# A change to a kernel

A Trainium2 kernel in Tile. Each change is traced through the code before it is run; then its result is given, and at the end why.

## The inputs

From the reference program:

~~~python
D_MODEL = 1024
BATCH = 1
SEQ = 1024
DEPTH = 1
HEAD_DIM = 64
NA_HEADS = 8
NA_WIDTH = NA_HEADS * HEAD_DIM
NA_KH = 8
NA_KW = 16
GRID_W = 64
SWA_Q_HEADS = 8
SWA_KV_HEADS = 2
SWA_WIDTH = SWA_Q_HEADS * HEAD_DIM
SWA_KV_WIDTH = SWA_KV_HEADS * HEAD_DIM
SWA_WINDOW = 128
SWA_BLOCK = 128
ROPE_THETA = 10000.0
MIX_WIDTH = NA_WIDTH + SWA_WIDTH
LN_EPS = 1e-5
MASK_VALUE = -1e30
SECTION_WIDTHS = (NA_WIDTH, NA_WIDTH, NA_WIDTH, NA_WIDTH, SWA_WIDTH, SWA_KV_WIDTH, SWA_KV_WIDTH, SWA_WIDTH)
IN_WIDTH = sum(SECTION_WIDTHS)
SPLIT_POINTS = tuple(sum(SECTION_WIDTHS[:i + 1]) for i in range(len(SECTION_WIDTHS) - 1))
DEEPNORM_ALPHA = (2.0 * DEPTH) ** 0.25
DEEPNORM_BETA = (8.0 * DEPTH) ** -0.25
kernel_name = "hymba_natten_swa_deepnorm_encoder"
_drawn_inputs = setup_inputs
def setup_inputs(seed: int = 0) -> dict:
    key = jax.random.key(seed)
    k_x, k_in, k_rpb, k_sink, k_out, k_g, k_b = jax.random.split(key, 7)
    x = jax.random.normal(k_x, (BATCH, SEQ, D_MODEL), jnp.float32)
    col_scale = jnp.concatenate([
        jnp.ones((2 * NA_WIDTH,), jnp.float32),
        jnp.full((NA_WIDTH,), DEEPNORM_BETA, jnp.float32),
        jnp.ones((NA_WIDTH + SWA_WIDTH + SWA_KV_WIDTH,), jnp.float32),
        jnp.full((SWA_KV_WIDTH,), DEEPNORM_BETA, jnp.float32),
        jnp.ones((SWA_WIDTH,), jnp.float32),
    ])
    w_in = jax.random.normal(k_in, (DEPTH, D_MODEL, IN_WIDTH), jnp.float32) * (D_MODEL ** -0.5) * col_scale
    rel_pos_bias = 0.02 * jax.random.normal(k_rpb, (DEPTH, NA_HEADS, 2 * NA_KH - 1, 2 * NA_KW - 1), jnp.float32)
    sink_logits = 0.5 * jax.random.normal(k_sink, (DEPTH, SWA_Q_HEADS), jnp.float32)
    w_out = jax.random.normal(k_out, (DEPTH, MIX_WIDTH, D_MODEL), jnp.float32) * (MIX_WIDTH ** -0.5) * DEEPNORM_BETA
    ln_gain = 1.0 + 0.02 * jax.random.normal(k_g, (DEPTH, D_MODEL), jnp.float32)
    ln_bias = 0.02 * jax.random.normal(k_b, (DEPTH, D_MODEL), jnp.float32)
    return {"x": x, "w_in": w_in, "rel_pos_bias": rel_pos_bias, "sink_logits": sink_logits,
            "w_out": w_out, "ln_gain": ln_gain, "ln_bias": ln_bias}
def setup_inputs(seed=0):
    import zlib
    import numpy as np
    out = dict(_drawn_inputs(seed))
    spreads = {}
    factors = {'rel_pos_bias': 64.0, 'sink_logits': 64.0, 'ln_gain': 7.316, 'ln_bias': 7.415}
    for name, (base, spread) in spreads.items():
        noise = np.random.default_rng([zlib.crc32(name.encode()), seed]).standard_normal(out[name].shape)
        drawn = base * np.exp(spread * noise) if base else spread * noise
        out[name] = __import__('jax').numpy.asarray(drawn.astype(out[name].dtype))
    for name, factor in factors.items():
        out[name] = (out[name] * factor).astype(out[name].dtype)
    return out
~~~

## The kernel

This version passes the check below. Parts that the changes do not touch are left out, as marked.

~~~python
from contextlib import ExitStack
import concourse.bass as bass
import concourse.tile as tile
from concourse import mybir
from concourse.masks import make_identity
F32 = mybir.dt.float32
F32R = mybir.dt.float32r
F16 = mybir.dt.float16
I32 = mybir.dt.int32
BF16 = mybir.dt.bfloat16
AF = mybir.ActivationFunctionType
ALU = mybir.AluOpType
S = 1024
D = 1024
HD = 64
GW = 64
ROWS = 16
KT = D // 128
ALPHA = 2.0 ** 0.25
EPS = 1e-5
NEG = -1e30
PSCALE = 2.0 ** 14
QSCALE = 2.0 ** -15
LTT, LPP, BP, BH, BR, ND, NA, NX, F1 = 1, 6, 2, 9, 5, 1, 1, 6, 0.2
NSPLIT, NP = 6, 2
ORDER = ["zb0", "z0", "zb1", "kb", "qb0", "z1", "qb1", "zb2", "qb2", "k0", "qb3", "zb3", "q0", "k1", "q1",
         "k2", "q2", "k3", "q3", "z2", "z3"]
NPRO = 6
NS = 21 - NPRO
ZPRO = (0, 1, 2, 5)
ZSUM = (1, 5, 13, 14)
# ... lines 32 to 41 stand in the diff
VA_STEP = [(0, 1, 1), (0, 1, 3), (1, 0, 1), (1, 0, 3)]
WO_TAG = ("wor", "wor", "raw", "raw") + ("wr",) * 5 + ("wor", "wor", "raw", "raw", "raw", "wr", "wr")
M_AT = [105, 112, 118, 120]
WO_PRE = (9, 10, 12, 13, 14, 15)
WO_POST = (7, 8)
WO_MAX = 72
EO = (4, 5, 6, 7, 0, 1, 2, 3)
LAST = ((0, 384), (384, 128))
NPE = 384
PRE_AT = (12, 20)
WO_AT = [80, 84, 88, 92, 128, 129, 130, 131]
WO_LD = [18, 22, 26, 30, 36, 39, 42, 45, 48, 112, 116, 33, 130, 130]
WIN0 = (0, 8, 24, 40)
WINW = (24, 32, 32, 24)
NROW = (11, 12)
NKEY = tuple(12 * w for w in WINW)
BOFF = (0, 23 * WINW[0], 23 * WINW[0], 23 * (WINW[0] + WINW[1]))
BTOT = 23 * (WINW[0] + WINW[1] + WINW[3])
ROPE_PERM = list(range(0, 16)) + list(range(32, 48)) + list(range(16, 32)) + list(range(48, 64))
SWAP = list(range(16, 32)) + list(range(0, 16))
def hybrid_block(ctx, tc, xT, x, wt, wv, wo, bias, sink, gain, lbias, cos, sin, bmask, out):
# ... lines 63 to 69 stand in the diff
    ps2 = ctx.enter_context(tc.tile_pool(name="ps2", bufs=2, space=PS))
    ps1 = ctx.enter_context(tc.tile_pool(name="ps1", bufs=1, space=PS))
    def bank(tag):
        bufs = {"pj": 2, "s": 4, "t": 2}[tag]
        return (ps1 if bufs == 1 else ps2).tile([128, 512], F32, tag=tag, name=f"ps_{tag}", bufs=bufs)
# ... lines 75 to 90 stand in the diff
    identf = const.tile([128, 128], F32, name="identf")
    make_identity(nc, identf)
    vb = zp.tile([128, 8, 2, 2, HD], F16, tag="zv", name="vb", bufs=1)
    vsc = const.tile([128, 1], F32, name="vsc")
    vrs = const.tile([128, 1], F32, name="vrs")
    vscb = const.tile([128, 2], F32, name="vscb")
    invt = const.tile([128, 2], F32, name="invt")
    NT = len(ORDER)
    xsc = const.tile([128, 1], F32, name="xsc")
    xrs = const.tile([128, 1], F32, name="xrs")
    NW = NPRO + 1
    wm = const.tile([128, 2 * NPRO + NS], F32, name="wm")
    wg = const.tile([128, NW], F32, name="wg")
    wsc = const.tile([128, NW], F32, name="wsc")
    inv = const.tile([128, NW], F32, name="inv")
    sg = const.tile([128, 3], F32, name="sg")
    cs = const.tile([128, 4, 128], BF16, name="cs")
    zc = const.tile([128, 4], F32, name="zc")
    zg = const.tile([128, 1], F32, name="zg")
    msc = const.tile([128, 1], F32, name="msc")
    zcol = const.tile([128, 3], F32, name="zcol")
    wom = const.tile([128, 16], F32, name="wom")
    wog = const.tile([128, 1], F32, name="wog")
    wos = const.tile([128, 1], F32, name="wos")
    oinv = const.tile([128, 1], F32, name="oinv")
    rsg = const.tile([128, 1], F32, name="rsg")
    junk = zp.tile([128, 2048], BF16, tag="ze", name="junk", bufs=1)
    ones = const.tile([128, 128], BF16, name="ones")
    bm = const.tile([128, 384], F32, name="bm")
    sk = const.tile([128, 8], F32, name="sk")
    nsk = const.tile([128, 8], F32, name="nsk")
    raws, parts, tiles = {}, {}, {}
    def stk(kind):
        if kind == "q":
            return tiles["kq"].tile([128, S], F16, tag="qs", name="qs", bufs=4)
        return tiles["kq"].tile([128, S], F16, tag="ks", name="ks", bufs=8)
# ... lines 127 to 136 left out
    def enq(eng, fn, *deps, prio=1, after=0):
        op = Op(eng, fn, deps, prio)
        if clock["step"] is not None:
            queues[eng].append(op)
        elif after:
            events.setdefault(ran[0] + after, []).append(op.emit)
# ... lines 143 to 146 left out
    def pop(eng, n, top=1, late=0):
        q = queues[eng]
        ready = [op for op in q if op.prio <= top and all(
            d.step is not None and d.step + d.lag < clock["step"] + late for d in op.deps)]
        ready = sorted(ready, key=lambda op: op.prio)[:n]
        for op in ready:
            q.remove(op)
            op.emit()
        return len(ready)
# ... lines 156 to 163 left out
    def w_load(m):
        if m < NL:
            raw = wp.tile([128, 4, 128], F32, tag="wr", name=f"wr{m}", bufs=5)
            nc.sync.dma_start(raw, wt[m // 2, m % 2])
            raws[m] = raw
    def w_split(m):
        if m >= NH:
            return
        def hi():
            h = wp.tile([128, 4, 128], F16, tag="wh", name=f"wh{m}", bufs=4)
            l = wp.tile([128, 4, 128], F16, tag="wl", name=f"wl{m}", bufs=4)
            parts[m] = (h, l)
            nc.scalar.activation(h, raws[m], AF.Copy, scale=scale)
        def lo():
            h, l = parts[m]
            raw = raws.pop(m)
            nc.gpsimd.tensor_scalar(raw, raw, scale, 1.0, op0=ALU.mult, op1=ALU.mult)
            nc.gpsimd.tensor_sub(l, raw, h)
        g = min(m // 2, NPRO)
        scale = wsc[:, g:g + 1]
        o = enq("act", hi, load_ops.get(("w", m)), prio=0.5)
        o = enq("pool", lo, o, prio=0.5)
        w_ops[m] = o
        if m + 5 < NL:
            load_ops["w", m + 5] = enq("sp", lambda: w_load(m + 5), o)
    w_ops, stk_ops, load_ops = {}, {}, {}
    scrap = wp.tile([128, S], BF16, name="scrap", bufs=1)
# ... lines 191 to 193 left out
    def w_scan(m):
        out = scrap[:, :512]
        if m // 2 in ZPRO:
            zabs.setdefault(m // 2, len(zabs))
            out = z_abs(m // 2)[:, 512 * (m % 2):512 * (m % 2) + 512]
        nc.scalar.activation(out, raws[m].rearrange("p k c -> p (k c)"), AF.Abs, accum_out=wm[:, m:m + 1])
    def z_tree(n):
        if n in zabs:
            a = z_abs(n).rearrange("p (k c) -> p k c", c=128)
            nc.vector.tensor_add(a[:, 0:4], a[:, 0:4], a[:, 4:8])
            nc.vector.tensor_add(a[:, 0:2], a[:, 0:2], a[:, 2:4])
            nc.vector.tensor_add(cs[:, zabs[n] % 4], a[:, 0], a[:, 1])
    def w_scale(n):
        g, v = wg[:, n:n + 1], inv[:, n:n + 1]
        c, m = (2 * n, 2) if n < NPRO else (2 * NPRO, NS)
        ps = bank("t")
        if n in ZPRO:
            m = 128
            nc.tensor.matmul(ps[:, :m], ones, cs[:, zabs[n] % 4], start=True, stop=True)
        else:
            nc.tensor.matmul(ps[:, :m], ones, wm.bitcast(BF16)[:, 2 * c + 1:2 * (c + m):2], start=True, stop=True)
        nc.vector.tensor_reduce(g, ps[:, :m], axis=mybir.AxisListType.X, op=ALU.max if n >= NPRO or n in ZPRO else ALU.add)
        nc.vector.tensor_scalar_max(g, g, 2.0 ** -30)
        nc.vector.tensor_scalar(v.bitcast(I32), g.bitcast(I32), 0x7F800000, None, op0=ALU.bitwise_and)
        nc.vector.tensor_scalar(wsc[:, n:n + 1].bitcast(I32), v.bitcast(I32), 0x7F800000, None, op0=ALU.bitwise_xor)
        nc.vector.tensor_scalar(v, v, xrs, 0.5, op0=ALU.mult, op1=ALU.mult)
        nk, nq = ORDER.index("kb"), ORDER.index("qb0")
        if n >= NPRO - 1:
            i = n - NPRO + 1
            nc.vector.tensor_scalar(vscb[:, i:i + 1], v, vsc, 0.5, op0=ALU.mult, op1=ALU.mult)
            nc.vector.tensor_scalar_mul(invt[:, i:i + 1], v, 0.5)
        if n == NPRO:
            for i, (a, b) in enumerate(((nk, nq), (nk, NPRO), (NPRO, NPRO))):
                nc.vector.tensor_scalar(sg[:, i:i + 1], inv[:, a:a + 1], inv[:, b:b + 1], -0.125 / QSCALE ** 2,
                                        op0=ALU.mult, op1=ALU.mult)
            nc.vector.reciprocal(rsg, sg[:, 2:3])
# ... lines 230 to 234 left out
    def split_hl(h, l, src, scaled, eng):
        def hi():
            if scaled:
                nc.scalar.activation(h(), src, AF.Copy, scale=QSCALE)
            else:
                nc.scalar.copy(h(), src)
        def lo():
            if scaled:
                nc.vector.scalar_tensor_tensor(l(), src, QSCALE, h(), op0=ALU.mult, op1=ALU.subtract)
            else:
                (nc.gpsimd if eng == "pool" else nc.vector).tensor_sub(l(), src, h())
        return hi, lo
    def split_q(p, half, src, dep=None):
        sl = slice(512 * half, 512 * half + 512)
# ... lines 249 to 251 left out
        for j in range(2):
            a, o = slice(64 * j, 64 * j + 64), slice(64 - 64 * j, 128 - 64 * j)
            hi, lo = split_hl(lambda j=j, a=a: own("q", p, j)[a, sl], lambda j=j, o=o: own("q", p, j)[o, sl],
                              src[a], dep is None, eng)
            o1 = enq("act", hi, dep, prio=prio, after=28 if dep else 0)
            ops.append(enq(eng, lo, o1, prio=prio, after=32 if dep else 0))
            stk_ops.setdefault((p, j, half), []).append(ops[-1])
        return ops
    def split_k(p, half, src, dep=None):
        sl = slice(512 * half, 512 * half + 512)
# ... lines 262 to 264 left out
        for j in range(2):
            a, o = slice(64 * j, 64 * j + 64), slice(64 - 64 * j, 128 - 64 * j)
            hi, lo = split_hl(lambda j=j, a=a: own("kh", p, j)[a, sl], lambda j=j, a=a: own("kl", p, j)[a, sl],
                              src[a], dep is None, eng)
# ... lines 269 to 273 left out
            ops.append(o2)
# ... lines 275 to 278 left out
    def rope(ps, half):
        live = clock["step"] is not None
        sl = slice(512 * half, 512 * half + 512)
        eng, mul = ("pool", nc.gpsimd) if live else ("dve", nc.vector)
        raw = tiles["ap"].tile([128, 512], F32, tag="va", name="rp_raw", bufs=6)
        sw = tiles["ap"].tile([128, 512], F32, tag="va", name="rp_sw", bufs=6)
        o1 = enq("act", lambda: nc.scalar.activation(raw, ps, AF.Copy, scale=QSCALE), prio=0)
        o2 = enq("dve", lambda: nc.vector.stream_shuffle(sw, raw, SWAP), o1, after=2)
        o3 = enq(eng, lambda: mul.tensor_mul(raw, raw, tiles["cos"][:, sl]), o2, after=3)
        o4 = enq(eng, lambda: mul.tensor_mul(sw, sw, tiles["sin"][:, sl]), o2, after=3)
        o5 = enq(eng, lambda: mul.tensor_add(raw, raw, sw), o3, o4, after=4)
        return raw, o1, o5
    def evac(name, half, ps):
        sl = slice(512 * half, 512 * half + 512)
# ... lines 293 to 295 left out
        if kind in ("kb", "qb"):
            raw, o1, o5 = rope(ps, half)
            if kind == "kb":
                split_k("b", half, raw, o5)
            else:
                split_q(f"b{p}", half, raw, o5)
# ... lines 302 to 309 left out
        if name in ORDER[:3]:
            nc.scalar.activation(zt[e][:, sl], ps, AF.Silu, scale=inv[:, n:n + 1])
            return []
        half_inv = invt[:, 0:1] if n < NPRO else invt[:, 1:2]
        o = enq("act", lambda: nc.scalar.activation(zt[e][:, sl], ps, AF.Tanh, scale=half_inv), prio=0)
        o2 = enq("dve", lambda: nc.vector.scalar_tensor_tensor(
            zt[e][:, sl], zt[e][:, sl], 1.0, ps, op0=ALU.add, op1=ALU.mult), o, prio=0)
        stk_ops.setdefault(name, []).append(o2)
# ... lines 318 to 322 left out
    def new_group():
        if len(groups) >= 2:
            need(*groups[-2])
        return bank("pj")
    def project(name):
        n = ORDER.index(name)
        w_split(2 * n + 2)
        for half in range(2):
            ps = new_group()
            for k in range(KT):
# ... lines 333 to 335 left out
                if n + 2 < NPRO and half == 0 and k == 4:
                    w_scan(2 * n + 4)
                if n + 2 < NPRO and half == 1 and k == 0:
                    w_scan(2 * n + 5)
                if half == 0 and k == 4:
                    w_split(2 * n + 3)
                if n + 2 < NPRO and half == 1 and k == 3:
                    z_tree(n + 2)
                if n + 2 < NPRO and half == 1 and k == 7:
                    w_scale(n + 2)
                for i, (a, b) in enumerate(((h, x16h), (h, x16l), (l, x16h))):
# ... lines 347 to 349 left out
                    nc.tensor.matmul(ps, a[:, k % 4, :], mv,
                                     start=(k == 0 and i == 0), stop=(k == KT - 1 and i == 2))
                    if not (k == KT - 1 and i == 2):
                        yield
            groups.append(evac(name, half, ps))
            yield
    fill = []
    def run_to(c):
        while ran[0] < c:
            pump(1)
            ran[0] += 1
            for fn in events.pop(ran[0], ()):
                fn()
    def pump(n):
        while n > 0 and fill:
            try:
                next(fill[0])
                n -= 1
            except StopIteration:
                fill.pop(0)
    WO_SEQ = [(e, a) for a in range(2) for e in EO[:4]] + [(e, a) for e in EO[4:] for a in range(2)]
    wo_raw = {}
    def wo_scan(n):
        nc.scalar.activation(scrap[:, :512], wo_raw[n], AF.Abs, accum_out=wom[:, n:n + 1])
    ordered = ExitStack()
    with ExitStack() as vctx:
        vp = vctx.enter_context(tc.tile_pool(name="vp", bufs=2))
        vw = vctx.enter_context(tc.tile_pool(name="vw", bufs=1))
        wvh, wvl = [], []
        warm = vp.tile([128, 128], F16, name="warm", bufs=1)
        nc.vector.memset(warm, 0.0)
        ps = bank("t")
# ... lines 382 to 405 stand in the diff
                nc.scalar.copy(h[:, a:b], raw[:, a:b])
                yield
            for a, b in zip(cuts, cuts[1:]):
                nc.vector.tensor_sub(l[:, a:b], raw[:, a:b], h[:, a:b].bitcast(F32))
                yield
        def interleave(*gens):
# ... lines 412 to 534 stand in the diff
            ps = bank("s")
            nc.tensor.transpose(ps[:, :128], vg.to_broadcast([128, 128]), identf)
            nc.vector.tensor_reduce(vg, ps[:, :128], axis=AXX, op=ALU.max)
            nc.vector.tensor_scalar_max(vg, vg, 2.0 ** -60)
            nc.vector.tensor_scalar(vsc.bitcast(I32), vg.bitcast(I32), 0x7F800000, None, op0=ALU.bitwise_and)
            nc.vector.tensor_scalar_mul(vsc, vsc, 2.0 ** -14)
            nc.vector.reciprocal(vrs, vsc)
            nc.vector.tensor_scalar_mul(vsc, vsc, 1.0 / PSCALE)
        vts = {}
        def v_part(t):
            if t > 0:
                vt, v3 = vts.pop(t - 1)
                nc.vector.scalar_tensor_tensor(vt[:, :, 1, :], v3, vrs, vt[:, :, 0, :], op0=ALU.mult, op1=ALU.subtract)
                nc.vector.tensor_copy(vb[:, t - 1], vt[:, 8:10])
                nc.sync.dma_start(
# ... lines 550 to 556 stand in the diff
        sums = {}
        def sum_load(j):
            if j < NS:
                i = SUMS[j]
                sums[i] = big_tile(f"ws{i}", (128, 2, 4, 128), F32)
                nc.sync.dma_start(sums[i], wt[NPRO + i].rearrange("h p k c -> p h k c"))
        zps = {}
        def z_sum(n):
            zps[n] = bank("t")
            nc.tensor.matmul(zps[n][:, :128], ones, cs[:, zabs[n] % 4], start=True, stop=True)
        def z_max(n):
            j = ZSUM.index(n - NPRO)
            nc.vector.tensor_reduce(zc[:, j:j + 1], zps.pop(n)[:, :128], axis=AXX, op=ALU.max)
        def sum_w(j):
            i = SUMS[j]
            t, c = sums[i].rearrange("p h k c -> p (h k c)"), 2 * NPRO + i
            if i >= NS - NR:
                for h in range(2):
                    raws[2 * (NPRO + i) + h] = sums[i][:, h]
            if i in DSUM:
                nc.vector.tensor_reduce(wm[:, c:c + 1], t, axis=AXX, op=ALU.add, apply_absolute_value=True)
            elif i in ZSUM:
                n = NPRO + i
                zabs[n] = len(zabs)
                nc.scalar.activation(z_abs(n), t, AF.Abs, accum_out=wm[:, c:c + 1])
                if i == ZSUM[-1]:
                    at(ran[0] + 70, z_tree, n)
                else:
                    for d, fn in ((23, z_tree), (47, z_sum), (51, z_max)):
                        at(ran[0] + d, fn, n)
            else:
                nc.scalar.activation(scrap, t, AF.Abs, accum_out=wm[:, c:c + 1])
            sum_load(j + 4)
        def at(c, fn, *a):
            events.setdefault(c, []).append(lambda: fn(*a))
        def m_scale(i):
# ... lines 593 to 595 left out
            elif i == 1:
                z_max(n)
                nc.vector.tensor_reduce(zg, zc, axis=AXX, op=ALU.max)
            elif i in (2, 3):
                for n in ZPRO[2 * i - 4:2 * i - 2]:
                    nc.vector.tensor_max(zg, zg, wg[:, n:n + 1])
            elif i == 4:
                nc.vector.tensor_scalar_max(zg, zg, 2.0 ** -30)
                nc.vector.tensor_mul(zg, zg, gm)
            elif i == 5:
                nc.vector.tensor_mul(zg, zg, vg)
                nc.vector.tensor_scalar_mul(zg, zg, 2.0 ** 13 / 60000.0)
            elif i == 6:
                nc.vector.reciprocal(msc, zg)
                nc.vector.tensor_mul(zcol[:, 0:1], vsc, msc)
            elif i == 7:
# ... lines 612 to 619 left out
        def wo_pre(i):
            wo_scan(WO_PRE[i])
            wo_raw.pop(WO_PRE[i])
# ... lines 623 to 632 left out
        for i in range(NS):
            at(14 + 14 * i, sum_w, i)
        at(219, w_scale, NPRO)
        fill.extend(project(n) for n in ORDER[:NPRO])
        run_to(100)
    rawp = ctx.enter_context(tc.tile_pool(name="rawp", bufs=3, reuse_waits="tile"))
    actx = ExitStack()
    tiles["kq"] = actx.enter_context(tc.tile_pool(name="kq", bufs=4, reuse_waits="tile"))
    ap = actx.enter_context(tc.tile_pool(name="ap", bufs=3, reuse_waits="tile"))
# ... lines 642 to 647 left out
    def gather_v(p, b):
        w = WINW[b]
        t = ap.tile([128, 4, 256], F16, tag="va", name=f"va{p}_{b}", bufs=6)
# ... lines 651 to 653 left out
    def unit_list():
        us = []
        for p in range(4):
            for j in range(2):
                for i in range(8):
                    us.append(("b", p, j, i, i % 2 == 1))
        for p in range(4):
            for j in range(2):
                for b in range(4):
                    for half in range(2):
                        us.append(("a", p, j, (b, half), half == 1))
        return us
    units = unit_list()
    split = [ap.tile([128, 3, 2, 128], F16, name=f"split{i}", bufs=1) for i in range(NSPLIT)]
# ... lines 668 to 682 left out
    def stage_load(u, i):
        g, p, j, t, _ = u
        n, _c = geom(u)
        if g == "a":
            b, half = t
            if half == 0 and b != 2:
# ... lines 689 to 695 left out
                op = enq("pool", lambda: nc.gpsimd.tensor_scalar(bv, bv, rsg, -1.0, op0=ALU.mult, op1=ALU.mult),
# ... lines 697 to 700 left out
    def stage_qk(u):
        g, p, j, t, _ = u
        n, _c = geom(u)
        ps = bank("s")
        m, end = n, 384
        if g == "a":
# ... lines 707 to 711 left out
            bias_t, op = st.pop((u, "b"))
            need(op)
            init = 3e38
        else:
# ... lines 716 to 721 left out
            init = nsk[:, h:h + 1]
# ... lines 723 to 726 left out
        if g == "b" and t < 2:
            nc.vector.tensor_copy(s0[:, 384:385], nsk[:, h:h + 1])
        elif units.index(u) == 64:
# ... lines 730 to 732 left out
        nc.vector.tensor_tensor_reduce(sn[:, :m], ps[:, :m], bias_t, sg[:, c:c + 1], init,
                                       op0=ALU.add, op1=ALU.min, accum_out=nm)
# ... lines 735 to 737 left out
    def stage_exp(u):
        n, _c = geom(u)
        m = n + 1 if u[0] == "b" else n
        sn, nm = st.pop((u, "sn")), st.pop((u, "nm"))
        pt = st.pop((u, "ps"))
# ... lines 743 to 747 left out
        nc.scalar.activation(pt[:, :m], sn[:, :m], AF.Exp, bias=nm, scale=-1.0, accum_out=sm[:, k:k + 1])
        st[u, "p"] = pt
    def stage_tr(u):
        g, p, j, t, _ = u
        n, ch = geom(u)
        pt = st.pop((u, "p"))
        c, m = ch[0], len(ch)
        hl = split[units.index(u) % NSPLIT]
        src = pt[:, :n].rearrange("p (k c) -> p k c", c=c)
        nc.scalar.activation(hl[:, :m, 0, :c], src, AF.Copy, scale=PSCALE)
        nc.vector.scalar_tensor_tensor(hl[:, :m, 1, :c], src, PSCALE, hl[:, :m, 0, :c],
                                       op0=ALU.mult, op1=ALU.subtract)
        tr = ap.tile([128, 6, 128], F16, tag="tr", name="tr", bufs=BH)
# ... lines 761 to 765 left out
    def stage_pv(q):
        ps = st[q, "o"] = bank("t")
        for m in range(4):
# ... lines 769 to 771 left out
            tr = st.pop((u, "tr"))
# ... lines 773 to 782 left out
            for i, (a, b_) in enumerate(mms):
                nc.tensor.matmul(ps[:, HD * m:HD * m + HD], a, b_, start=(i == 0), stop=(i == len(mms) - 1))
    def stage_on(q):
        g, p, j, h = quad(q)
        ps = st.pop((q, "o"))
        ri = ap.tile([128, 4], F32, tag="ri", name="ri", bufs=4)
        nc.vector.reciprocal(ri, st.pop((q, "sm")))
        if j == 0:
            on[g, p, h] = ap.tile([128, 4, 2, HD], F32, tag="on", name="on", bufs=2)
        nc.vector.tensor_mul(on[g, p, h][:, :, j, :], ps[:, :4 * HD].rearrange("p (m e) -> p m e", e=HD),
                             ri.unsqueeze(2).to_broadcast([128, 4, HD]))
    def stage_ot(q):
# ... lines 795 to 798 left out
        ps = bank("t")
        o = on.pop((g, p, h))
        for i in range(4):
            nc.tensor.transpose(ps[:, 128 * i:128 * i + 128], o[:, i].rearrange("p h e -> p (h e)"), identf)
        if g == "b":
            z = zt[4 + p][:, 512 * h:512 * h + 512]
            nc.vector.scalar_tensor_tensor(z, ps, z_col(4 + p), z, op0=ALU.mult, op1=ALU.mult)
        else:
            for i in range(2):
                b = 2 * h + i
                z = zt[p].rearrange("p (r c) -> p r c", c=GW)[:, :, 16 * b:16 * b + 16]
                src = ps[:, 256 * i:256 * i + 256].rearrange("p (r c) -> p r c", c=16)
                nc.vector.scalar_tensor_tensor(z, src, z_col(p), z, op0=ALU.mult, op1=ALU.mult)
# ... lines 812 to 817 left out
    def pump_to(u):
        n = 0
        for k, c in enumerate(FILL_N):
# ... lines 821 to 825 left out
    def m_alloc(e, pool):
        if pool is big:
            t = big_tile(f"m{e}", (128, 2, S), F16)
        else:
            t = pool.tile([128, 2, S], F16, tag="m", name=f"m{e}", bufs=4)
# ... lines 831 to 835 left out
    def wo_max():
        nc.vector.tensor_reduce(wog, wom, axis=mybir.AxisListType.X, op=ALU.max)
    def wo_turn():
        ps = bank("t")
        nc.tensor.transpose(ps[:, :128], wog.to_broadcast([128, 128]), identf)
        wo_parts["max"] = ps
    def wo_scale(i):
        if i == 0:
            nc.vector.tensor_reduce(wog, wo_parts.pop("max")[:, :128], axis=mybir.AxisListType.X, op=ALU.max)
            nc.vector.tensor_scalar_max(wog, wog, 2.0 ** -30)
        elif i == 1:
            nc.vector.tensor_scalar(wog.bitcast(I32), wog.bitcast(I32), 0x7F800000, None, op0=ALU.bitwise_and)
            nc.vector.reciprocal(wos, wog)
        else:
            nc.vector.tensor_scalar_mul(wos, wos, 2.0 ** 14)
            nc.vector.tensor_scalar(oinv, zg, wog, 2.0 ** -14 / ALPHA, op0=ALU.mult, op1=ALU.mult)
    def wo_load(n):
        if n < 16:
            tag = WO_TAG[n]
            pool, bufs = (rawp, 3) if tag == "raw" else (wp, {"wr": 5, "wor": 2}[tag])
            raw = pool.tile([128, 512], F32, tag=tag, name=f"wor{n}", bufs=bufs)
            e, a = WO_SEQ[n]
            nc.sync.dma_start(raw, wo[e, :, 512 * a:512 * a + 512])
            wo_raw[n] = raw
    wo_ops = {}
    def wo_split(n):
        def hi():
            if n < 8:
                if n % 2 == 0:
                    wo_pair[0] = big_tile(f"wo{n}", (128, 2, 2, 512), F16)
                t = wo_pair[0][:, n % 2]
            else:
                t = tiles["fp"].tile([128, 2, 512], F16, tag="wo", name=f"wo{n}", bufs=8)
            wo_parts[n] = [t[:, 0, :], t[:, 1, :]]
            if 8 <= n < 14:
                nc.scalar.copy(wo_parts[n][0], wo_raw[n])
            else:
                nc.scalar.activation(wo_parts[n][0], wo_raw[n], AF.Copy, scale=wos)
        def lo():
            h, l = wo_parts[n]
            raw = wo_raw.pop(n)
            if 8 <= n < 14:
                (nc.vector if q == "dve" else nc.gpsimd).tensor_sub(l, raw, h)
            elif q == "dve":
                nc.vector.scalar_tensor_tensor(l, raw, wos, h, op0=ALU.mult, op1=ALU.subtract)
            else:
                nc.gpsimd.tensor_scalar(raw, raw, wos, 1.0, op0=ALU.mult, op1=ALU.mult)
                nc.gpsimd.tensor_sub(l, raw, h)
# ... lines 884 to 890 left out
    def m_queue(e):
        m_alloc(e, big)
        m_ops[e] = []
        for h in (slice(0, 512), slice(512, S)):
            o = enq("act", lambda h=h: nc.scalar.copy(mh[e][:, h], zt[e][:, h]))
            m_ops[e].append(enq("pool", lambda h=h: nc.gpsimd.tensor_sub(
# ... lines 897 to 901 left out
    def out_mms(t, a, ps, es, c=None):
        o, w = (0, 512) if c is None else LAST[c]
        ts, cs = slice(128 * t, 128 * t + 128), slice(o, o + w)
        ps = ps[:, o:o + w]
        for e in es:
# ... lines 907 to 910 left out
            for i, (lh, rh) in enumerate(((mh[e], woh), (mh[e], wol), (ml[e], woh))):
                nc.tensor.matmul(ps, lh[:, ts], rh[:, cs],
# ... lines 913 to 915 left out
    def out_head(ts, es, tag):
        for t in ts:
            if tag == "pj":
                obank[t, 0] = new_group()
                groups.append([])
            elif tag is not None:
                obank[t, 0] = bank(tag)
        for e in es:
            for t in ts:
                yield from out_mms(t, 0, obank[t, 0], [e])
    def final():
        actx.close()
        fp = ctx.enter_context(tc.tile_pool(name="fp", bufs=2, reuse_waits="tile"))
# ... lines 929 to 933 left out
        for n in range(8, 14):
            nc.gpsimd.tensor_scalar(wo_raw[n], wo_raw[n], wos, 1.0, op0=ALU.mult, op1=ALU.mult)
        for e in EO[4:]:
            m_split(e, slice(0, 512), nc.scalar.copy, nc.vector.tensor_sub)
            for n in (WO_SEQ.index((e, 0)), WO_SEQ.index((e, 1))):
                wo_split(n)
        for e in EO[4:]:
            m_split(e, slice(512, S), nc.scalar.copy, nc.vector.tensor_sub)
        gb, bb = gain_tile[0], zslot("bb")
        nc.sync.dma_start(bb, lbias.partition_broadcast(128))
        xrs, stats = {}, {}
        def x_load(t):
            if t < 8:
                xrs[t] = fp.tile([128, D], F32, tag="xr", name="xr", bufs=NX)
                nc.sync.dma_start(xrs[t], x[t])
        def residual(t, a, ps, c=None):
# ... lines 950 to 954 left out
            for n, o, w in pieces:
                xv = xrs[t][:, 512 * a + o:512 * a + o + w]
                nc.vector.scalar_tensor_tensor(xv, ps[:, o:o + w], oinv, xv, op0=ALU.mult, op1=ALU.add)
                nc.vector.bn_stats(stats[t][:, n, :], xv)
        def row_stats(t):
# ... lines 960 to 962 left out
            nc.scalar.activation(sd, mv[:, 1:2], AF.Sqrt, bias=eps, scale=ALPHA ** 2)
# ... lines 964 to 971 left out
        def norm_last(t):
            ts = slice(128 * t, 128 * t + 128)
            xr = xrs[t]
# ... lines 975 to 991 left out
        def norm(t):
            ts = slice(128 * t, 128 * t + 128)
            xr = xrs[t]
# ... lines 995 to 1028 left out
        ps = bank(next(tags))
# ... lines 1030 to 1151 left out
    for half in range(2):
# ... lines 1153 to 1177 left out
def kernel(**inputs):
# ... lines 1179 to 1183 left out
    for name in _NAMES:
        a = host[name]
        arrays[f"in_{name}"] = a
        args.append(nc.dram_tensor(f"in_{name}", a.shape, mybir.dt.from_np(a.dtype), kind="ExternalInput").ap())
# ... lines 1188 to 1192 left out
~~~

## The check

Each version is built for the chip and then run in the instruction-level simulator with its race detector on. The run must end, and the outputs must be finite and agree with the reference within bounds. A version can fail by a data race, a semaphore race, a deadlock, NaN or inf, wrong values, a read of memory that it has not written, or a refusal by the build. The simulator fills memory that was never written with NaN and refuses most reads of bytes that still belong to an earlier tile. Tile gives a tile its slot at its first write; tiles of one tag take their slots in the order in which the code first writes them, while other ready work may be reordered; a deadlock over slots is found when the kernel is built. The race detector takes semaphore waits and drains, with what follows from them, as order. Queue order serves between TensorE's matmuls and transposes, except in the row-tile case below; on another engine it does not order a compute instruction's write after an earlier compute instruction's read, whatever the distance. It also counts as data races, when nothing orders them, two engines on one PSUM bank and 32-partition quadrant, reads included; two matmuls from different row tiles of one tiling mode into one bank and quadrant; and two Pool instructions in which different Q7 cores both read or both write the same 16 partitions, the cores being counted from each operand's start partition. A wait on an engine's compute instruction covers its earlier compute instructions. Most reads of SBUF or PSUM bytes last written under another tensor's name are refused, padding included.

## Change 1, to the kernel above

~~~diff
--- before.py
+++ after.py
@@ -32,10 +32,11 @@
 DSUM = (4, 7)
 SUMS = list(range(11)) + [13, 11, 14, 12]
 NR = 8
+SCALE_AT = ((5, 4), (7, 0))
 FILL = ORDER[NPRO:]
 FILL_AT = [0, 8, 17, 25, 33, 41, 49, 57, 66, 74.5, 82.5, 91, 99, 107, 114, 121.5, 124, 126, 128, 131, 136]
 ZTAG = {"z3": "zv", "zb3": "zc", "z2": "zs", "zb1": "zd", "zb2": "ze"}
-X1AT = 4
+X2POOL = (1, 3, 5)
 Z3_END = 119
 WIN_AT = [186, 202, 218, 234]
 VA_AT = [46, 49, 52, 55]
@@ -63,7 +64,7 @@
     nc = tc.nc
     PS = bass.MemoryType.PSUM
     const = ctx.enter_context(tc.tile_pool(name="const", bufs=1))
-    big = ctx.enter_context(tc.tile_pool(name="big", bufs=8))
+    big = ctx.enter_context(tc.tile_pool(name="big", bufs=4))
     wp = ctx.enter_context(tc.tile_pool(name="wp", bufs=3))
     zp = ctx.enter_context(tc.tile_pool(name="zp", bufs=1))
     dram = ctx.enter_context(tc.tile_pool(name="dram", bufs=1, space=bass.MemoryType.DRAM))
@@ -75,16 +76,18 @@
     vd = dram.tile([4, S, 256], F16, name="vd")
     vwin = [dram.tile([4, ROWS, WINW[b] * 256], F16, name=f"vwin{b}") for b in range(4)]
     taken = [0]
-    def big_tile(name, shape=(128, 2, 512), dt=F32R):
+    def big_tile(name, shape, dt):
         n = taken[0]
         taken[0] += 1
-        tag = "big" if n < 8 or 16 <= n < 24 or n >= 32 + NS else "big2"
-        return big.tile(list(shape), dt, tag=tag, name=name)
-    xh, xl, x16h, x16l = {}, {}, {}, {}
-    for half in range(2):
-        for k in range(KT):
-            t = big_tile(f"x{half}{k}")
-            xh[half, k], xl[half, k] = t[:, 0, :], t[:, 1, :]
+        return big.tile(list(shape), dt, tag="xb" if n % 8 < 4 else "xc", name=name)
+    xh, xl, x1, x1pair, x16h, x16l = {}, {}, {}, [], {}, {}
+    for k in range(KT):
+        t = big.tile([128, 2, 512], F32R, tag="xa" if k < 4 else "xb", name=f"x0{k}")
+        xh[k], xl[k] = t[:, 0, :], t[:, 1, :]
+    for k in range(0, KT, 2):
+        t = big.tile([128, 2, 512], F32, tag="xc", name=f"x1{k}")
+        x1[k], x1[k + 1] = t[:, 0, :], t[:, 1, :]
+        x1pair.append(t.rearrange("p i c -> p (i c)"))
     zt = {}
     def zslot(name, tag="z"):
         return zp.tile([128, S], F32, tag=tag, name=name, bufs=3 if tag == "z" else 1)
@@ -382,24 +385,27 @@
         for _ in range(27):
             nc.tensor.matmul(ps[:, :128], warm, warm, start=True, stop=True)
         nc.vector.memset(ones, 2.0 ** -13)
-        def load_x(half, k, cuts=(0, 512)):
+        def load_x(k, cuts=(0, 512)):
             raw = vp.tile([128, 512], F32, tag="xr", name="xraw", bufs=4)
             for q, a, b in zip((nc.scalar, nc.sync) if len(cuts) == 3 else (nc.sync,), cuts, cuts[1:]):
-                q.dma_start(raw[:, a:b], xT[half, k, :, a:b])
+                q.dma_start(raw[:, a:b], xT[0, k, :, a:b])
                 yield
             for a, b in zip(cuts, cuts[1:]):
-                (nc.scalar.copy if len(cuts) == 2 else nc.vector.tensor_copy)(xh[half, k][:, a:b], raw[:, a:b])
+                (nc.scalar.copy if len(cuts) == 2 else nc.vector.tensor_copy)(xh[k][:, a:b], raw[:, a:b])
                 yield
             for a, b in zip(cuts, cuts[1:]):
-                nc.vector.tensor_sub(xl[half, k][:, a:b], raw[:, a:b], xh[half, k][:, a:b].bitcast(F32))
+                nc.vector.tensor_sub(xl[k][:, a:b], raw[:, a:b], xh[k][:, a:b].bitcast(F32))
                 yield
+        wvr = []
+        wvm = vw.tile([128, KT], F32, name="wvm")
         def load_wv(k, cuts=(0, 640)):
-            raw = vp.tile([128, 640], F32, tag="wvr", name="wvraw", bufs=3)
+            raw = vp.tile([128, 640], F32, tag="wvr", name="wvraw", bufs=8)
+            wvr.append(raw)
             for q, a, b in zip((nc.sync, nc.scalar), cuts, cuts[1:]):
                 q.dma_start(raw[:, a:b], wv[k, :, a:b])
                 yield
-            h = vw.tile([128, 640], F32R, name=f"wvh{k}")
-            l = vw.tile([128, 640], F32R, name=f"wvl{k}")
+            h = vw.tile([128, 640], F32R, tag=f"vh{k}", name=f"wvh{k}")
+            l = vw.tile([128, 640], F32R, tag=f"vl{k}", name=f"wvl{k}")
             wvh.append(h)
             wvl.append(l)
             for a, b in zip(cuts, cuts[1:]):
@@ -412,123 +418,191 @@
             gens = list(gens)
             while gens:
                 gens = [g for g in gens if next(g, g) is not g]
-        def v_mms(ps, t, a, k, passes=(0, 1, 2)):
-            ts = slice(128 * (t % 4), 128 * (t % 4) + 128)
-            cs = slice(320 * a, 320 * a + 320)
-            for i in passes:
-                lh, rh = ((xh, wvh), (xl, wvh), (xh, wvl))[i]
-                nc.tensor.matmul(ps[:, :320], lh[t // 4, k][:, ts], rh[k][:, cs],
-                                 start=(k == 0 and i == 0), stop=(k == KT - 1 and i == 2))
         AXX = mybir.AxisListType.X
-        xm = const.tile([128, 16], F32, name="xm")
         gm = const.tile([128, 1], F32, name="gm")
-        def x_max(half, k):
-            i = 8 * half + k
-            nc.vector.tensor_reduce(xm[:, i:i + 1], xh[half, k].bitcast(F32), axis=AXX, op=ALU.max,
-                                    apply_absolute_value=True)
-        staged = [0]
-        def stage(name):
-            tag = ("xr", "xr", "xr", "xr", "wvr", "wvr", "wvr", "vt", "vt", "vt")[staged[0] % 10]
-            staged[0] += 1
-            if tag == "xr":
-                return vp.tile([128, 512], F32, tag="xr", name=name, bufs=4)
-            return vp.tile([128, 640], F32, tag=tag, name=name, bufs=3)[:, :512]
-        def x_scale():
-            ps = bank("t")
-            nc.tensor.transpose(ps[:, :128], gm.to_broadcast([128, 128]), identf)
-            nc.vector.tensor_reduce(gm, ps[:, :128], axis=AXX, op=ALU.max)
+        vo = const.tile([128, 1], F32, name="vo")
+        wvs = const.tile([128, 1], F32, name="wvs")
+        wv16h, wv16l = {}, {}
+        def wv_scan(k):
+            nc.scalar.activation(scrap[:, :640], wvr[k], AF.Abs, accum_out=wvm[:, k:k + 1])
+        xm = const.tile([128, 12], F32, name="xm")
+        def x_max(i, src):
+            nc.vector.tensor_reduce(xm[:, i:i + 1], src, axis=AXX, op=ALU.max, apply_absolute_value=True)
+        def wv_scale(ps):
+            nc.tensor.matmul(ps[:, 320:328], ones, wvm.bitcast(BF16)[:, 1:2 * KT:2], start=False, stop=True,
+                             skip_group_check=True)
+            nc.vector.tensor_reduce(vo, ps[:, 320:328], axis=AXX, op=ALU.max)
+            nc.vector.tensor_scalar_max(vo, vo, 2.0 ** -30)
+            nc.vector.tensor_scalar(vo.bitcast(I32), vo.bitcast(I32), 0x7F800000, None, op0=ALU.bitwise_and)
+            nc.vector.tensor_scalar(wvs.bitcast(I32), vo.bitcast(I32), 0x7F800000, None, op0=ALU.bitwise_xor)
+        def wv_hi(k):
+            tag = f"vl{k}" if k < 6 else f"vx{k}"
+            t = vw.tile([128, 2, 640], F16, tag=tag, name=f"wf{k}")
+            wv16h[k], wv16l[k] = t[:, 0, :], t[:, 1, :]
+            nc.scalar.activation(wv16h[k], wvr[k], AF.Copy, scale=wvs)
+        def wv_lo(k):
+            nc.vector.scalar_tensor_tensor(wv16l[k], wvr[k], wvs, wv16h[k], op0=ALU.mult, op1=ALU.subtract)
+        def x_turn(ps):
+            nc.tensor.matmul(ps[:, 320:448], gm.to_broadcast([128, 128]), identf, start=False, stop=True,
+                             skip_group_check=True)
+        def x_scale(ps):
+            nc.vector.tensor_reduce(gm, ps[:, 320:448], axis=AXX, op=ALU.max)
             nc.vector.tensor_scalar_max(gm, gm, 2.0 ** -16)
             nc.vector.tensor_scalar(xrs.bitcast(I32), gm.bitcast(I32), 0x7F800000, None, op0=ALU.bitwise_and)
             nc.vector.tensor_scalar_mul(xrs, xrs, 2.0 ** -14)
             nc.vector.reciprocal(xsc, xrs)
-        x2raw = {}
-        x2 = [(h, k) for h in range(2) for k in range(KT)]
-        def x2_load(j):
-            if j < len(x2):
-                x2raw[j] = stage("xraw2")
-                nc.sync.dma_start(x2raw[j], xT[x2[j]])
-        def x16_part(j):
-            half, k = x2[j]
-            raw = x2raw.pop(j)
+        def x16_alloc(half, k):
             if k % 2 == 0:
-                t = big_tile(f"xf{half}{k}", (128, 2, 2, 512), F16)
+                t = big.tile([128, 2, 2, 512], F16, tag="xd" if half else "xa", name=f"xf{half}{k}")
                 for i in range(2):
                     x16h[half, k + i], x16l[half, k + i] = t[:, i, 0, :], t[:, i, 1, :]
-            h, l = x16h[half, k], x16l[half, k]
-            nc.scalar.activation(h, raw, AF.Copy, scale=xsc)
-            if k in (1, 3) or (half, k) == (0, 5):
+        def x1_hi(k):
+            if k < 6:
+                nc.scalar.activation(x16h[1, k], x1[k], AF.Copy, scale=xsc)
+            else:
+                nc.vector.tensor_scalar_mul(x16h[1, k], x1[k], xsc)
+        def x1_lo(k):
+            nc.vector.scalar_tensor_tensor(x16l[1, k], x1[k], xsc, x16h[1, k], op0=ALU.mult, op1=ALU.subtract)
+        x2raw = {}
+        def x2_load(k):
+            if k < 4:
+                x2raw[k] = vp.tile([128, 512], F32, tag="xr", name="xraw2", bufs=4)
+            else:
+                x2raw[k] = vp.tile([128, 640], F32, tag="wvr", name="xraw2", bufs=8)[:, :512]
+            nc.sync.dma_start(x2raw[k], xT[0, k])
+        def x2_hi(k):
+            x16_alloc(0, k)
+            nc.scalar.activation(x16h[0, k], x2raw[k], AF.Copy, scale=xsc)
+        def x2_lo(k):
+            raw, h, l = x2raw.pop(k), x16h[0, k], x16l[0, k]
+            if k in X2POOL:
                 nc.gpsimd.tensor_scalar(raw, raw, xsc, 1.0, op0=ALU.mult, op1=ALU.mult)
                 nc.gpsimd.tensor_sub(l, raw, h)
             else:
                 nc.vector.scalar_tensor_tensor(l, raw, xsc, h, op0=ALU.mult, op1=ALU.subtract)
-        v32 = [vw.tile([128, 640], F32, name=f"v32_{t}") for t in range(8)]
+        v32 = {}
         vm = vw.tile([128, 8], F32, name="vm")
         def v_out(ps, t, a):
+            if t not in v32:
+                v32[t] = vw.tile([128, 640], F32, tag=f"vh{t}", name=f"v32_{t}")
             cs = slice(320 * a, 320 * a + 320)
-            nc.scalar.copy(v32[t][:, cs], ps[:, :320])
+            if t < 4:
+                nc.scalar.copy(v32[t][:, cs], ps[:, :320])
+            else:
+                nc.scalar.activation(v32[t][:, cs], ps[:, :320], AF.Copy, scale=vo)
         def v_max(t):
             nc.vector.tensor_reduce(vm[:, t:t + 1], v32[t], axis=AXX, op=ALU.max, apply_absolute_value=True)
-        tags = ("pj", "pj", "s", "s", "t", "t", "s", "s")
-        banks = [bank(t) for t in tags]
+        ROT = ("pj", "s", "t", "s")
+        banks = {(t, a): bank(ROT[t]) for a in range(2) for t in range(4)}
         ordered.enter_context(tc.manual_schedule())
-        first = load_wv(0, (0, 320, 640)), load_x(0, 0, (0, 256, 512))
+        first = load_wv(0, (0, 320, 640)), load_x(0, (0, 256, 512))
         for i in (0, 1, 1):
             next(first[i])
         interleave(*first)
-        interleave(load_wv(1), load_x(0, 1))
+        wv_scan(0)
+        def ahead(k):
+            interleave(load_wv(k), load_x(k))
+            wv_scan(k)
+            if k > 1:
+                x_max(k - 2, xh[k - 2].bitcast(F32))
+        ahead(1)
         for k in range(KT):
             if k + 2 < KT:
-                interleave(load_wv(k + 2), load_x(0, k + 2))
-            if k >= X1AT:
-                interleave(load_x(1, 2 * (k - X1AT)))
-                interleave(load_x(1, 2 * (k - X1AT) + 1))
-                x_max(0, k - X1AT)
+                ahead(k + 2)
+            if k + 3 == KT:
+                for j in range(KT):
+                    nc.sync.dma_start(x1[j], xT[1, j])
+                for j in (6, 7):
+                    x_max(j, xh[j].bitcast(F32))
+                x_max(8, x1pair[0])
             for ps in ([0], [1], [2]) if k == 0 else ([0, 1, 2],):
-                for a in range(2):
-                    for t in range(4):
-                        v_mms(banks[2 * t + a], t, a, k, ps)
+                for g in range(8):
+                    a, t = divmod(g, 4)
+                    for i in ps:
+                        lh, rh = ((xh, wvh), (xl, wvh), (xh, wvl))[i]
+                        nc.tensor.matmul(banks[t, a][:, :320], lh[k][:, 128 * t:128 * t + 128],
+                                         rh[k][:, 320 * a:320 * a + 320],
+                                         start=(k == 0 and i == 0), stop=(k == KT - 1 and i == 2))
+                    if (k, g) == SCALE_AT[0]:
+                        wv_scale(banks[t, a])
+                        for j in range(KT):
+                            wv_hi(j)
+                        for j in range(1, 4):
+                            x_max(8 + j, x1pair[j])
+                        nc.vector.tensor_reduce(gm, xm, axis=AXX, op=ALU.max)
+                    if (k, g) == SCALE_AT[1]:
+                        x_turn(banks[t, a])
+                        x_scale(banks[t, a])
+                        nc.vector.tensor_scalar(vo, vo, xrs, 0.5, op0=ALU.mult, op1=ALU.mult)
         for m in range(5):
             w_load(m)
-        for j in range(10):
-            x2_load(j)
+        for k in range(4):
+            x2_load(k)
         nc.sync.dma_start(bm, bmask)
         nc.sync.dma_start(sk, sink)
         for nm, src, tag in (("cos", cos, "zc"), ("sin", sin, "zs")):
             tiles[nm] = zslot(nm, tag)
             nc.sync.dma_start(tiles[nm], src)
-        for i in range(8):
-            v_out(banks[i], i // 2, i % 2)
+        for k in range(KT):
+            x16_alloc(1, k)
+        x1_hi(6)
+        x1_hi(7)
+        for k in range(KT):
+            wv_lo(k)
+        x1_hi(0)
+        v_out(banks[0, 0], 0, 0)
+        v_out(banks[1, 0], 1, 0)
+        x1_hi(1)
+        v_out(banks[2, 0], 2, 0)
+        v_out(banks[3, 0], 3, 0)
+        for k in range(2, 6):
+            x1_hi(k)
+        for t in range(4):
+            v_out(banks[t, 1], t, 1)
+        for k in range(KT):
+            x1_lo(k)
         for k in range(4, KT):
-            x_max(0, k)
+            x2_load(k)
+        for m in range(4):
+            w_scan(m)
+        for n in range(2):
+            z_tree(n)
         for k in range(KT):
-            x_max(1, k)
-        nc.vector.tensor_reduce(gm, xm, axis=AXX, op=ALU.max)
-        for i in range(8):
-            if i in (0, 1):
-                w_scan(2 * i)
-                w_scan(2 * i + 1)
-            if i == 5:
-                nc.vector.tensor_scalar_mul(nsk, sk, -1.0)
-            ps = bank(tags[i])
+            x2_hi(k)
+        for k in X2POOL:
+            x2_lo(k)
+        def v16(ps, t, a, k, i):
+            lh, rh = ((x16h, wv16h), (x16h, wv16l), (x16l, wv16h))[i]
+            nc.tensor.matmul(ps[:, :320], lh[1, k][:, 128 * t:128 * t + 128], rh[k][:, 320 * a:320 * a + 320],
+                             start=(k == 0 and i == 0), stop=(k == KT - 1 and i == (2 if a == 0 else 2)))
+        set_a = [bank(r) for r in ROT]
+        for i in range(3):
             for k in range(KT):
-                v_mms(ps, 4 + i // 2, i % 2, k)
-                if i == 1 and k == 2:
-                    x_scale()
-                if i in (1, 2) and k == 4:
-                    z_tree(i - 1)
-                if i in (2, 3) and k == 4:
-                    w_scale(i - 2)
-            if 1 <= i < 5:
-                for j in range(4 * (i - 1), 4 * (i - 1) + 4):
-                    x16_part(j)
-                    x2_load(j + 10)
-            v_out(ps, 4 + i // 2, i % 2)
-            if i >= 3:
-                v_max(i - 3)
-            if i in (3, 4):
-                w_split(i - 3)
-        for t in range(5, 8):
-            v_max(t)
+                for t in range(4):
+                    v16(set_a[t], t, 0, k, i)
+        for t in range(4):
+            v_out(set_a[t], 4 + t, 0)
+        for k in (0, 2):
+            x2_lo(k)
+        set_b = [bank(r) for r in ROT]
+        for n, t in enumerate((2, 0, 1, 3)):
+            for k in range(KT):
+                for i in range(3):
+                    v16(set_b[t], t, 1, k, i)
+                if (n, k) == (0, 6):
+                    w_scale(0)
+                    w_split(0)
+                    w_split(1)
+                    x2_lo(4)
+                    x2_lo(6)
+                    x2_lo(7)
+                if (n, k) == (1, 5):
+                    w_scale(1)
+                    nc.vector.tensor_scalar_mul(nsk, sk, -1.0)
+                    for j in range(4):
+                        v_max(j)
+            v_out(set_b[t], 4 + t, 1)
+            v_max(4 + t)
         vg = const.tile([128, 1], F32, name="vg")
         def v_scale():
             nc.vector.tensor_reduce(vg, vm, axis=AXX, op=ALU.max)
@@ -550,7 +624,7 @@
                     vd[:, 128 * (t - 1):128 * t, :].rearrange("q p e -> p q e"),
                     vt[:, 0:8].rearrange("p (q h) i e -> p q (h i e)", h=2))
             if t < 8:
-                vt = vp.tile([128, 10, 2, HD], F16, tag=("vt", "wvr")[t % 2], name=f"vt{t}", bufs=3)
+                vt = vp.tile([128, 10, 2, HD], F16, tag="wvr", name=f"vt{t}", bufs=8)
                 v3 = v32[t].rearrange("p (h e) -> p h e", e=HD)
                 nc.scalar.activation(vt[:, :, 0, :], v3, AF.Copy, scale=vrs)
                 vts[t] = vt, v3
~~~

### Trace

1. The diff, hunk by hunk.
 - Constants: `SCALE_AT`, `X2POOL` added, `X1AT` removed.
 - `big`: bufs 8 to 4; tags `big`/`big2` become `xa`, `xb`, `xc`, `xd`. `big_tile` alternates `xb`/`xc` from n = 0. Half 0 of x stays F32R; half 1 becomes four raw F32 pair tiles.
 - `load_x`, `load_wv`: half 0 only; `wvr` gets 8 buffers and is kept; `wvh`, `wvl` get tags `vh{k}`, `vl{k}`.
 - Helpers: scale of wv and x inside open PSUM banks (columns 320 up), F16 splits of wv and x, `v32` in tags `vh{t}`.
 - Main order: phase 1 for tokens 0..511 in F32R, then `set_a`, `set_b` for tokens 512..1023 in F16.
 - `vt` moves to tag `wvr`, bufs 8.

2. Space. `big`: 2 tags x 8 x 4096 = 65536 B before; 4 x 4 x 4096 = 65536 B now. `vw`: 24 x 2560 = 61440 B before; now vh 8, vl 8, vx 2, so 18 x 2560 = 46080 B. `vp`: wvr and vt were 6 x 2560, now 8 x 2560, 5120 B more. The net is about 10 KiB less, so there is no space fault.

3. Slots of `xa`, `xd`. x00..x03 take `xa`; `xf00, xf02, xf04, xf06` follow them. Their readers are the `tensor_sub` in `load_x`, phase 1 matmuls k = 0..3 and `x_max(0..3)`, all emitted before `x2_hi(0)`. `xd` gets just four tiles. Closed.

4. Slots of `xb`, `xc`. Sums 0..3 follow x04..x07 and sums 4..7 follow the x1 pairs, whose last readers are `x1_lo`. Sum 8 (loaded at `sum_w(4)`) replaces sum 0, already scanned. Kept raws have positions 7..14: `xc` holds 7, 12, 13, 14 and `xb` holds 8..11, four each. Tile 15 replaces 7, tile 16 replaces 8, tile 20 replaces 12: the same distance of eight as the old `big2`. The four `wo` pairs and the four `m_queue` tiles would make 15..22. A ninth tile would formerly have gone to `big`; the lines that count the `m_queue` calls are left out. `EO[:4]`/`EO[4:]` suggest four.

5. Does `wv_hi(5)` deadlock? `SCALE_AT[0]` = (5, 4), so `wv_hi(j)` for all j is emitted after group 4 of k = 5. For j = 5 the tag is `vl5`, and groups 5, 6, 7 of k = 5 still read `wvl[5]` later in the code. ScalarE must wait there for TensorE. Does TensorE need anything ScalarE does afterwards?
 - `ahead(7)` ran at the top of k = 5, so `wvh`, `wvl`, `xh`, `xl` for 6 and 7 were issued before.
 - k = 6 group 4 writes bank (0,1) and waits for the DVE reduce of `vo`. DVE ahead of it has `x_max(6..8)`, which wait for loads only.
 - `x_turn` at (7, 0) needs `gm`, again DVE and DMA only.
 There is no cycle between engines. wf6 and wf7 use fresh `vx` slots, which avoids waiting for the k = 6 and 7 readers. A build that placed everything in one total order would fail, but other ready work may proceed, so the stall ends at group 7.

6. PSUM in open groups. `wv_scale` writes `ps[:, 320:328]` of bank (0,1) with `start=False`. That bank's first matmul (k = 0, i = 0) had `start=True`. The Trainium skill's PSUM page says such a matmul clears the bits over the whole 2 KiB bank for the quadrants written, here all four. Columns 320 up stay clear, so this write overwrites and disturbs no sum in 0..319. `x_turn` writes 320..447 of bank (0,0) after that group's last matmul; same reasoning. Is the DVE read a collision with later matmuls? They touch one bank of one tile, and Tile orders same-bank accesses of two engines, so k = 6 waits.

7. Scale values. `wvm` columns 0..7 are written by `wv_scan(0..7)`, the last in `ahead(7)`. The bitcast `[:, 1:16:2]` gives 8 upper halves, matching 320:328. For std 0.0186, a sum of 640 x 128 magnitudes is near 1215; times 2**-13 is 0.148, so `vo` = 2**-3. The xor gives `wvs` = 2/vo = 16; the largest weight becomes about 1.5, safe in F16. `xm` has 12 columns: 0..5 from `ahead`, 6, 7, 8 at k = 5, 9..11 after `wv_scale`; all written before `gm`. `x_turn` forms sum over k of gm[k]·I[k,n] = gm[n] on every row. x scaled by 2**14 over its power of two stays below about 2**15. Then `vo` becomes vo·xrs·0.5, and x/xrs · 2w/vo times that is xw. `wvs` was taken from the old `vo`, in DVE order ahead of the change. Values close.

8. `wvr`. Eight raws stay until `wv_lo`. `x2_load(4..7)` takes slots 0..3 and is issued after all `wv_lo`. vt0..vt3 follow raws 4..7, vt4..vt7 follow x2 raws 4..7, read by `x2_lo(4..7)` emitted before. `xr`: x2 0..3 follow raws 4..7. Closed.

9. `v32`. Tile t goes to `vh{t}`, whose wvh readers ended with phase 1. Both halves are written before `v_max(t)`: 0..3 at (1, 5), 4+t after its `v_out`. `vm` gets all eight columns.

10. PSUM slots after phase 1. `pj`: (0,0), (0,1), A0, B0. `s`: (1,0), (3,0), (1,1), (3,1), A1, A3, B1, B3. `t`: warm, (2,0), (2,1), A2, B2, then `w_scale(0)` on A2's slot, then `w_scale(1)`. Is B2 free at (1, 5)? `set_b` runs t = 2 first and `v_out(set_b[2], 6, 1)` is emitted at the end of n = 0, so yes. ScalarE ahead of that `v_out` has the `w_split` copies, which need `w_scale(0)` on DVE, which needs only A2's `v_out`, earlier. No cycle.

11. F16 products. `set_a`: i outer, k inner, start at (0,0), stop at k = 7, i = 2. `set_b`: k outer, same ends. Operands are h·h, h·l, l·h with `x16h[1, k]` and 320 columns; output rows go to 4 + t. All `x1_hi`, `wv_hi`, `x1_lo`, `wv_lo` are emitted before.

12. `x2_lo` covers 1, 3, 5, then 0, 2, then 4, 6, 7: all eight, before `project`. The Pool ones overwrite `raw` in place after `x2_hi` reads it; Tile tracks that. Pool operands are SBUF only. `z_tree(0..1)` follow `w_scan(0..3)` and precede `w_scale(0..1)`. `nsk` is still written once.

13. Weighing. Nothing found breaks values, space or order. The riskiest access is `wv_hi(5)` into `vl5` while groups 5..7 still read `wvl[5]`; it closes because `ahead(k + 2)` issues the operands of those matmuls and of k = 6, 7 beforehand. Left over are how strictly the manual schedule treats that wait and the uncounted later `big_tile` calls. The forecast is a pass.

Verdict before the run: it passes the check (chance of passing: 73 in 100).

### Result

The version passed the check. It also gave the right result on a Trainium2 chip.

## Why change 1 passed

A near version read memory that it had not written, or went out of bounds:

~~~text
RuntimeError: Attempt to read data for sbuf tensor x12_89 (id: 15) accessed memory that's uninitialized
~~~

From that version to this one:

~~~diff
--- before.py
+++ after.py
@@ -510,5 +510,5 @@
             if k + 2 < KT:
                 ahead(k + 2)
-            elif k + 2 == KT:
+            if k + 3 == KT:
                 for j in range(KT):
                     nc.sync.dma_start(x1[j], xT[1, j])
~~~

The place that broke in the near version is the order of the `x1` loads and their scans. `SCALE_AT[0]` is `(5, 4)`: after group 4 of k = 5 the code emits `x_max(8 + j, x1pair[j])` for j = 1..3, then reduces all of `xm` into `gm`. With KT = 8, `if k + 3 == KT:` fires at k = 5, at the top of that trip, so the eight `nc.sync.dma_start(x1[j], xT[1, j])` and `x_max` 6, 7 and 8 are emitted before those reads.

It must also be `if`: at k = 5, `k + 2 < KT` holds, so an `elif` branch would be skipped.

The near version has `elif k + 2 == KT:`, which fires at k = 6, one trip after the scans. The message names `x12_89`; `name=f"x1{k}"` with k = 2 gives `x12`, which is `x1pair[1]`, the tile read by the j = 1 scan, the first of the three. The columns of `xm` for 6, 7 and 8 would likewise have been unwritten when `gm` was reduced; that was not reached. The deciding rule, in the check and the message, is that bytes must be written before they are read.

The trace in hindsight. The forecast was right. Step 7 comes nearest: it places columns 6, 7, 8 at k = 5 and 9..11 after `wv_scale`. It never sets the `x1` loads against the `x1pair` reads, and step 13 names `wv_hi(5)` as riskiest instead.

False in step 5: "which wait for loads only". `x_max(6)` and `x_max(7)` read `xh`, written by `nc.scalar.copy`; those copies are emitted before `wv_hi`, so no cycle follows. For the same reason "again DVE and DMA only", said there of `gm`, is false: `gm` reduces all of `xm`, and columns 1..7 come from `xh` tiles that ScalarE wrote.

False in step 10: "which needs only A2's `v_out`". The matmul in `w_scale(0)` also reads `cs` from `z_tree(0)`, emitted earlier.

Step 4 leaned on left-out `m_queue` calls. The pass does not show that count; it shows that the slots serve the calls that are made and that the `vl5` wait ends in this build.

To carry over. When a scan is tied to one loop trip by a constant such as `SCALE_AT` and its loads to another by a condition on k, work out both trip numbers and check that the loads are emitted first, including whether an `elif` can be reached on that trip.
